# Filler TensorE matmuls at the end of the routing phase, in both layers

A Trainium2 kernel in raw Bass, reviewed for correctness before it was run.

## The reference

~~~python
import jax, jax.numpy as jnp
from jax import lax
import numpy as np
D_MODEL = 1024
BATCH = 1
SEQ = 128
DEPTH = 2
DEC_BATCH = 1
DEC_SEQ = 256
PAST_LEN = 128
GRID_W = 64
N_ATTN_LAYERS = (DEPTH + 1) // 2
N_FOURIER_LAYERS = DEPTH // 2
HEAD_DIM = 64
ATTN_WIDTH = D_MODEL // 2
N_HEADS = ATTN_WIDTH // HEAD_DIM
N_KV_HEADS = N_HEADS // 4
KV_GROUPS = N_HEADS // N_KV_HEADS
KV_WIDTH = N_KV_HEADS * HEAD_DIM
WINDOW = 128
Q_BLOCK = 128
POOL_WINDOWS = (2, 4, 8, 16)
POOL_GROUPS = len(POOL_WINDOWS)
POOL_WIDTH = D_MODEL // 2
POOL_GROUP_DIM = POOL_WIDTH // POOL_GROUPS
MIX_IN_A = ATTN_WIDTH + 2 * KV_WIDTH + POOL_WIDTH
MIX_OUT_A = ATTN_WIDTH + POOL_WIDTH
FOURIER_GROUPS = 4
FOURIER_WIDTH = D_MODEL
FOURIER_GROUP_DIM = FOURIER_WIDTH // FOURIER_GROUPS
N_EXPERT_GROUPS = 4
EXPERTS_PER_GROUP = 4
N_EXPERTS = N_EXPERT_GROUPS * EXPERTS_PER_GROUP
TOP_K = 2
D_EXPERT = D_MODEL // 2
ROPE_THETA = 10000.0
EPS = 1e-6
NEG = -1e30
kernel_name = "hybrid_dit_window_pool_fourier_hmoe_step"
def rmsnorm(x, g):
    xf = x.astype(jnp.float32)
    y = xf * lax.rsqrt(jnp.mean(xf * xf, axis=-1, keepdims=True) + EPS)
    return (y * g.astype(jnp.float32)).astype(x.dtype)
def adaln(cond, w, b):
    m = jax.nn.silu(cond) @ w + b
    return jnp.split(m[:, None, :], 6, axis=-1)
def modulate(x, g, shift, scale):
    return rmsnorm(x, g) * (1 + scale) + shift
def axial_rope(x):
    T = x.shape[1]
    rows = T // GRID_W
    row = jnp.repeat(jnp.arange(rows), GRID_W).astype(jnp.float32)
    col = jnp.tile(jnp.arange(GRID_W), rows).astype(jnp.float32)
    half = HEAD_DIM // 2
    nf = half // 2
    freqs = ROPE_THETA ** (-jnp.arange(nf, dtype=jnp.float32) / nf)
    xf = x.astype(jnp.float32)
    def rot(xh, pos):
        ang = pos[:, None] * freqs[None, :]
        cos = jnp.cos(ang)[None, :, None, :]
        sin = jnp.sin(ang)[None, :, None, :]
        x1, x2 = xh[..., :nf], xh[..., nf:]
        return jnp.concatenate([x1 * cos - x2 * sin, x1 * sin + x2 * cos], axis=-1)
    out = jnp.concatenate([rot(xf[..., :half], row), rot(xf[..., half:], col)], axis=-1)
    return out.astype(x.dtype)
def sink_softmax(s, sink):
    sk = sink.astype(jnp.float32).reshape(1, N_KV_HEADS, KV_GROUPS, 1, 1)
    m = jnp.maximum(jnp.max(s, axis=-1, keepdims=True), sk)
    p = jnp.exp(s - m)
    return p / (jnp.sum(p, axis=-1, keepdims=True) + jnp.exp(sk - m))
def context_attention(q, k, v, sink):
    B, L = q.shape[:2]
    nb = L // Q_BLOCK
    scale = HEAD_DIM ** -0.5
    qb = q.reshape(B, nb, Q_BLOCK, N_KV_HEADS, KV_GROUPS, HEAD_DIM).transpose(1, 0, 2, 3, 4, 5)
    def block(qblk):
        s = jnp.einsum('bqkgd,bskd->bkgqs', qblk, k).astype(jnp.float32) * scale
        p = sink_softmax(s, sink).astype(v.dtype)
        return jnp.einsum('bkgqs,bskd->bqkgd', p, v)
    o = lax.map(block, qb)
    return o.transpose(1, 0, 2, 3, 4, 5).reshape(B, L, ATTN_WIDTH)
def latent_attention(q, k, v, k_ctx, v_ctx, sink):
    B, T = q.shape[:2]
    nb = T // Q_BLOCK
    span = Q_BLOCK + 2 * WINDOW
    scale = HEAD_DIM ** -0.5
    pad = ((0, 0), (WINDOW, WINDOW), (0, 0), (0, 0))
    kp = jnp.pad(k, pad)
    vp = jnp.pad(v, pad)
    qg = q.reshape(B, T, N_KV_HEADS, KV_GROUPS, HEAD_DIM)
    def block(b):
        start = b * Q_BLOCK
        qblk = lax.dynamic_slice_in_dim(qg, start, Q_BLOCK, axis=1)
        kw = lax.dynamic_slice_in_dim(kp, start, span, axis=1)
        vw = lax.dynamic_slice_in_dim(vp, start, span, axis=1)
        qpos = start + jnp.arange(Q_BLOCK)
        kpos = start - WINDOW + jnp.arange(span)
        valid = (kpos[None, :] >= 0) & (kpos[None, :] < T) & (jnp.abs(qpos[:, None] - kpos[None, :]) <= WINDOW)
        s_win = jnp.einsum('bqkgd,bskd->bkgqs', qblk, kw).astype(jnp.float32) * scale
        s_win = jnp.where(valid[None, None, None], s_win, NEG)
        s_ctx = jnp.einsum('bqkgd,bskd->bkgqs', qblk, k_ctx).astype(jnp.float32) * scale
        p = sink_softmax(jnp.concatenate([s_win, s_ctx], axis=-1), sink).astype(v.dtype)
        return (jnp.einsum('bkgqs,bskd->bqkgd', p[..., :span], vw)
                + jnp.einsum('bkgqs,bskd->bqkgd', p[..., span:], v_ctx))
    o = lax.map(block, jnp.arange(nb))
    return o.transpose(1, 0, 2, 3, 4, 5).reshape(B, T, ATTN_WIDTH)
def multiscale_pool(u, pool_w, pool_scale):
    B, T, _ = u.shape
    uf = u.reshape(B, T, POOL_GROUPS, POOL_GROUP_DIM).astype(jnp.float32)
    cs = jnp.concatenate([jnp.zeros((B, 1, POOL_GROUPS, POOL_GROUP_DIM), jnp.float32),
                          jnp.cumsum(uf, axis=1)], axis=1)
    half = jnp.asarray(np.array(POOL_WINDOWS) // 2)[None, :]
    t = jnp.arange(T)[:, None]
    lo = jnp.clip(t - half, 0, T)
    hi = jnp.clip(t + half, 0, T)
    gidx = jnp.arange(POOL_GROUPS)[None, :]
    ssum = cs[:, hi, gidx, :] - cs[:, lo, gidx, :]
    cnt = (hi - lo).astype(jnp.float32)[None, :, :, None]
    pooled = (ssum / cnt - uf).astype(u.dtype)
    y = jnp.einsum('btgc,gcd->btgd', pooled, pool_w)
    return y.reshape(B, T, POOL_WIDTH) * pool_scale
def fourier_mix(u):
    B, T, _ = u.shape
    ug = u.reshape(B, T, FOURIER_GROUPS, FOURIER_GROUP_DIM).astype(jnp.float32)
    f = jnp.fft.fft2(ug, axes=(1, 3), norm='ortho').real
    return f.astype(u.dtype).reshape(B, T, FOURIER_WIDTH)
def attn_pool_project(h, w_in, q_g, k_g):
    B, T, _ = h.shape
    z = h @ w_in
    q, k, v, u = jnp.split(z, [ATTN_WIDTH, ATTN_WIDTH + KV_WIDTH, ATTN_WIDTH + 2 * KV_WIDTH], axis=-1)
    q = rmsnorm(q.reshape(B, T, N_HEADS, HEAD_DIM), q_g)
    k = rmsnorm(k.reshape(B, T, N_KV_HEADS, HEAD_DIM), k_g)
    v = v.reshape(B, T, N_KV_HEADS, HEAD_DIM)
    return q, k, v, u
def hier_moe(h, wg, bg, we, be, w1, w3, w2):
    B, T, D = h.shape
    x = h.reshape(-1, D)
    pg = jax.nn.softmax((x @ wg).astype(jnp.float32) + bg.astype(jnp.float32), axis=-1)
    pg_top, g_idx = lax.top_k(pg, 1)
    le = ((x @ we).astype(jnp.float32) + be.astype(jnp.float32)).reshape(-1, N_EXPERT_GROUPS, EXPERTS_PER_GROUP)
    le_g = jnp.einsum('ng,nge->ne', jax.nn.one_hot(g_idx[:, 0], N_EXPERT_GROUPS, dtype=jnp.float32), le)
    pe = jax.nn.softmax(le_g, axis=-1)
    pe_top, e_idx = lax.top_k(pe, TOP_K)
    wts = pg_top * pe_top / jnp.sum(pe_top, axis=-1, keepdims=True)
    ids = g_idx * EXPERTS_PER_GROUP + e_idx
    comb = jnp.einsum('nk,nke->ne', wts, jax.nn.one_hot(ids, N_EXPERTS, dtype=jnp.float32)).astype(x.dtype)
    h1 = jnp.einsum('nd,edf->nef', x, w1)
    h3 = jnp.einsum('nd,edf->nef', x, w3)
    a = jax.nn.silu(h1) * h3 * comb[:, :, None]
    return jnp.einsum('nef,efd->nd', a, w2).reshape(B, T, D)
def setup_inputs(seed: int = 0) -> dict:
    key = jax.random.key(seed)
    ks = jax.random.split(key, 26)
    n = jax.random.normal
    D = D_MODEL
    return {
        'x_prompt': n(ks[0], (BATCH, SEQ, D), jnp.float32),
        'x_sample': n(ks[1], (DEC_BATCH, DEC_SEQ, D), jnp.float32),
        'cache_k': n(ks[2], (DEC_BATCH, N_ATTN_LAYERS, PAST_LEN, N_KV_HEADS, HEAD_DIM), jnp.float32),
        'cache_v': n(ks[3], (DEC_BATCH, N_ATTN_LAYERS, PAST_LEN, N_KV_HEADS, HEAD_DIM), jnp.float32),
        'c': n(ks[4], (DEC_BATCH, D), jnp.float32),
        'c_ctx': n(ks[5], (D,), jnp.float32),
        'ada_w': n(ks[6], (DEPTH, D, 6 * D), jnp.float32) * (0.5 * D ** -0.5),
        'ada_b': n(ks[7], (DEPTH, 6 * D), jnp.float32) * 0.01,
        'norm_mix': 1.0 + 0.02 * n(ks[8], (DEPTH, D), jnp.float32),
        'norm_ffn': 1.0 + 0.02 * n(ks[9], (DEPTH, D), jnp.float32),
        'a_w_in': n(ks[10], (N_ATTN_LAYERS, D, MIX_IN_A), jnp.float32) * D ** -0.5,
        'a_q_norm': 1.0 + 0.02 * n(ks[11], (N_ATTN_LAYERS, HEAD_DIM), jnp.float32),
        'a_k_norm': 1.0 + 0.02 * n(ks[12], (N_ATTN_LAYERS, HEAD_DIM), jnp.float32),
        'a_sink': 0.5 * n(ks[13], (N_ATTN_LAYERS, N_HEADS), jnp.float32),
        'pool_w': n(ks[14], (N_ATTN_LAYERS, POOL_GROUPS, POOL_GROUP_DIM, POOL_GROUP_DIM), jnp.float32) * POOL_GROUP_DIM ** -0.5,
        'pool_scale': 1.0 + 0.1 * n(ks[15], (N_ATTN_LAYERS, POOL_WIDTH), jnp.float32),
        'a_w_out': n(ks[16], (N_ATTN_LAYERS, MIX_OUT_A, D), jnp.float32) * MIX_OUT_A ** -0.5,
        'f_w_in': n(ks[17], (N_FOURIER_LAYERS, D, FOURIER_WIDTH), jnp.float32) * D ** -0.5,
        'f_w_out': n(ks[18], (N_FOURIER_LAYERS, FOURIER_WIDTH, D), jnp.float32) * FOURIER_WIDTH ** -0.5,
        'router_g_w': n(ks[19], (DEPTH, D, N_EXPERT_GROUPS), jnp.float32) * D ** -0.5,
        'router_g_b': n(ks[20], (DEPTH, N_EXPERT_GROUPS), jnp.float32) * 0.01,
        'router_e_w': n(ks[21], (DEPTH, D, N_EXPERTS), jnp.float32) * D ** -0.5,
        'router_e_b': n(ks[22], (DEPTH, N_EXPERTS), jnp.float32) * 0.01,
        'moe_w1': n(ks[23], (DEPTH, N_EXPERTS, D, D_EXPERT), jnp.float32) * D ** -0.5,
        'moe_w3': n(ks[24], (DEPTH, N_EXPERTS, D, D_EXPERT), jnp.float32) * D ** -0.5,
        'moe_w2': n(ks[25], (DEPTH, N_EXPERTS, D_EXPERT, D), jnp.float32) * D_EXPERT ** -0.5,
    }
def reference(x_prompt, x_sample, cache_k, cache_v, c, c_ctx, ada_w, ada_b, norm_mix, norm_ffn,
              a_w_in, a_q_norm, a_k_norm, a_sink, pool_w, pool_scale, a_w_out, f_w_in, f_w_out,
              router_g_w, router_g_b, router_e_w, router_e_b, moe_w1, moe_w3, moe_w2):
    xp, xs = x_prompt, x_sample
    cond_ctx = c_ctx[None, :]
    new_k, new_v = [], []
    for l in range(DEPTH):
        i = l // 2
        mp = adaln(cond_ctx, ada_w[l], ada_b[l])
        ms = adaln(c, ada_w[l], ada_b[l])
        hp = modulate(xp, norm_mix[l], mp[0], mp[1])
        hs = modulate(xs, norm_mix[l], ms[0], ms[1])
        if l % 2 == 0:
            qp, kp, vp, up = attn_pool_project(hp, a_w_in[i], a_q_norm[i], a_k_norm[i])
            new_k.append(kp)
            new_v.append(vp)
            op = jnp.concatenate([context_attention(qp, kp, vp, a_sink[i]),
                                  multiscale_pool(up, pool_w[i], pool_scale[i])], axis=-1) @ a_w_out[i]
            qs, ks_, vs, us = attn_pool_project(hs, a_w_in[i], a_q_norm[i], a_k_norm[i])
            qs = axial_rope(qs)
            ks_ = axial_rope(ks_)
            os_ = jnp.concatenate([latent_attention(qs, ks_, vs, cache_k[:, i], cache_v[:, i], a_sink[i]),
                                   multiscale_pool(us, pool_w[i], pool_scale[i])], axis=-1) @ a_w_out[i]
        else:
            op = fourier_mix(hp @ f_w_in[i]) @ f_w_out[i]
            os_ = fourier_mix(hs @ f_w_in[i]) @ f_w_out[i]
        xp = xp + mp[2] * op
        xs = xs + ms[2] * os_
        hp = modulate(xp, norm_ffn[l], mp[3], mp[4])
        hs = modulate(xs, norm_ffn[l], ms[3], ms[4])
        xp = xp + mp[5] * hier_moe(hp, router_g_w[l], router_g_b[l], router_e_w[l], router_e_b[l],
                                   moe_w1[l], moe_w3[l], moe_w2[l])
        xs = xs + ms[5] * hier_moe(hs, router_g_w[l], router_g_b[l], router_e_w[l], router_e_b[l],
                                   moe_w1[l], moe_w3[l], moe_w2[l])
    new_cache_k = jnp.stack(new_k, axis=1)
    new_cache_v = jnp.stack(new_v, axis=1)
    return (xp, xs, new_cache_k, new_cache_v)
_drawn_inputs = setup_inputs
def setup_inputs(seed=0):
    import zlib
    import numpy as np
    out = dict(_drawn_inputs(seed))
    spreads = {}
    factors = {'cache_k': 4.015,
     'cache_v': 3.495,
     'ada_b': 3.368,
     'norm_mix': 2.96,
     'norm_ffn': 3.689,
     'a_q_norm': 8.0,
     'a_k_norm': 3.168,
     'a_sink': 8.0,
     'router_g_b': 7.449,
     'router_e_b': 8.0}
    for name, (base, spread) in spreads.items():
        noise = np.random.default_rng([zlib.crc32(name.encode()), seed]).standard_normal(out[name].shape)
        drawn = base * np.exp(spread * noise) if base else spread * noise
        out[name] = __import__('jax').numpy.asarray(drawn.astype(out[name].dtype))
    for name, factor in factors.items():
        out[name] = (out[name] * factor).astype(out[name].dtype)
    return out
~~~

## The kernel before

This version passed the check below.

Parts that the change does not touch are left out, as marked.

~~~python
from contextlib import ExitStack
import concourse.bass as bass
from concourse import mybir
import numpy as np
F32 = mybir.dt.float32
F32R = mybir.dt.float32r
BF16 = mybir.dt.bfloat16
I32 = mybir.dt.int32
ALU = mybir.AluOpType
ACT = mybir.ActivationFunctionType
AX = mybir.AxisListType
P = 128
D = 1024
KT = D // P
L = 2
SEQ = 128
DEC = 256
TOK = SEQ + DEC
NT = TOK // P
PAST = 128
HD = 64
NH = 8
NKV = 2
AW = NH * HD
KVW = NKV * HD
PW = 512
NPG = 4
POOL_REACH = [(0, SEQ + 8), (SEQ - 8, 2 * SEQ)]
ZW = AW + 2 * KVW + PW
QKW = AW + KVW
NQK = NH + NKV
NE = 16
NG = 4
EPG = 4
DE = 512
FC = DE // P
FG = 4
FD = D // FG
HALF = 512
BLK = 64
PAIRS = 2 * TOK
NPAIR = NE // 2
QUAD = 4 * BLK
HIGH_SPLIT = 768
NQUAD = NE // 4
END_PARTS = [(0, HALF), (HALF, HALF + HALF // 2), (HALF + HALF // 2, D)]
NOV = (PAIRS - NE) // BLK
NTHR = -(-TOK // BLK) - 1
EPS = 1e-6
GRID_W = 64
WINDOW = 128
LOWEST = -3.0e38
NS = 7
SLOT = KT * HALF
ADA_C = 6 * D // HALF
W_IN_COLS = [512, 256, 512]
ADA = [(0, n) for n in range(10)] + [(1, n) for n in (0, 1, 2, 3, 6, 7, 8, 9)] + [(0, 10), (0, 11)] + \
      [(1, n) for n in (4, 5, 10, 11)]
GATE_CHUNKS = (4, 5, 10, 11)
JOINED_BANK = 6
MIX_GATE = [ADA.index((l, 4)) for l in range(L)]
LAST_GATE = [ADA.index((l, 10)) for l in range(L)]
GATES = [n for n in range(len(ADA)) if ADA[n][1] in GATE_CHUNKS]
JOINED = [range(6, 10)]
SUMMED = [range(10, 14), range(14, 18)]
PE_SUMMED = [10, 13]
DVE_SUMMED = [n for g in SUMMED for n in g if n not in PE_SUMMED]
FIRST_OF = {n: g[0] for g in [*JOINED, SUMMED[0]] for n in g}
LAST_OF = {n: g[-1] for g in [*JOINED, *SUMMED] for n in g}
COND_AT = 12
PICK_AT = 16
ADA_TURN = [*range(10), 18, 19, *SUMMED[0], 20, 21, *SUMMED[1], 22, 23]
READ_ONCE = [n for n in ADA_TURN if LAST_OF.get(n, n) == n]
ROW_OF = {n: i % 2 for i, n in enumerate(READ_ONCE)}
def constant_columns():
    out = {}
    p = np.arange(P)
    out["ident"] = np.eye(P)
    out["eps"], out["unused"] = np.full((P, 1), EPS), np.zeros((P, 7))
    out["before"] = (p[:, None] < p[None, :]).astype(float)
    for n in range(2):
        out[f"spread{n}"] = np.tile(((p[:, None] % 32 == n) | (p[:, None] % 32 == n + 2)).astype(float), (1, P))
# ... lines 83 to 124 left out
FH = FD // 2
FEATURE_SLOTS = np.arange(FH)
CTX_T, LAT_T = SEQ // 2 + 1, DEC // 2 + 1
FREQ_SLOTS = np.concatenate([np.arange(0, FH, 2), np.arange(1, FH, 2)])
# ... lines 129 to 158 left out
CONST, N_CONST = places(constant_columns())
ATT, N_ATT = places(attention_columns())
FOUR, N_FOUR = places(fourier_columns())
class Turns:
    def __init__(self, banks):
        self.banks, self.at, self.filled = banks, 0, 0
        self.emptied = {"act": 0, "dve": 0}
        self.last = {}
        self.of = {}
    def fill(self, key, who, bank=None, whole=True):
        if bank is None:
            bank = self.banks[self.at % len(self.banks)]
            self.at += 1
        before = None
# ... lines 173 to 193 left out
    def next_bank(self, i):
        return self.banks[(self.at + i) % len(self.banks)]
    def all_free(self):
        self.at = 0
        self.last = {}
def plan():
# ... lines 200 to 249 left out
    def route(l):
        n = LAST_GATE[l]
        free = [t.next_bank(i) for i in range(3, len(t.banks))] + ([] if l else [7])
        last_tile = [bank for bank in free if bank not in (2, 3)][0:2]
        others = [bank for bank in free if bank not in last_tile]
# ... lines 255 to 317 left out
    t.add(("pooled", NPG - 1), "act")
    t.banks = list(range(JOINED_BANK))
    ada_product(5)
    ada_read(4)
# ... lines 322 to 356 left out
    t.all_free()
    t.banks = list(range(7))
    t.fill(("ada", 20), "dve")
    t.fill(("ada", 21), "dve", bank=7)
# ... lines 361 to 392 left out
def build(nc, x_prompt, x_sample, cache_k, cache_v, ada_w,
# ... lines 394 to 412 left out
    N_WIN = [1, 5, 6]
    N_WOUT = [4 + 3 + 9, 4 + 3 + 10]
    LATE = {n: N_WOUT[1] + 1 + i for i, n in enumerate((18, 19, 13))}
    N_FIN = [N_MIX1 + 2, N_MIX1 + 4]
    N_FOUT = [N_MIX1 + 7, N_MIX1 + 9]
    SECOND = {20: 0, 21: 1, 14: 3, 15: 5, 16: 6, 17: 8, 22: 10, 23: 11}
# ... lines 419 to 428 left out
    R_MIX, R_FFN, R_CCTX, R_C, R_PS = 0, L * KT, 2 * L * KT, 2 * L * KT + KT, 2 * L * KT + 2 * KT
    N_ROWS = R_PS + NPG
    N_BROWS = L * 6 * KT
    ctx = ExitStack()
    with ctx:
        slab_at = (nc.sbuf_base + 31) // 32 * 32
        slab = (nc.sbuf_usable_end - slab_at) // 32 * 32 - 64
        ctx.enter_context(nc.sbuf_tensor("slab", [P, slab // 4], F32))
# ... lines 437 to 445 left out
        def sem(name):
            return ctx.enter_context(nc.semaphore(name))
# ... lines 448 to 450 left out
        T = sb("T", [P, KT, TOK])
        Z = sb("Z", [P, 7424])
        gate_b = sb("gate_b", [P, 2, D])
        special = sb("special", [P, max(N_ATT, N_FOUR)])
        cst = sb("cst", [P, N_CONST])
        before_bf, ones_bf = (sb(f"{k}_bf", [P, P], BF16)[:, :] for k in ("before", "ones"))
        Ms = sb("Ms", [P, NT + 1, NE], BF16)
# ... lines 458 to 482 left out
        PT = Z[:, at:at + 4 * TOK].rearrange("p (b n) -> p b n", b=4)
# ... lines 484 to 487 left out
        PC = sb("PC", [P, NH, P])
# ... lines 489 to 492 left out
        PL = hflat[:, 0:NH * TOK].rearrange("p (h n) -> p h n", h=NH)
        N_BAND = ATT["band_ctx"][0]
        PB = special[:, N_BAND:N_BAND + 6 * TOK].rearrange("p (h n) -> p h n", h=6)
# ... lines 496 to 510 left out
        VW = 2 * FH + 1
        def times(half, row):
            out = []
            for at, n, first in ((0, SEQ, 0), (CTX_T, DEC, SEQ)):
                out.append((half[:, at:at + n // 2 + 1], row[:, first:first + n // 2 + 1], False))
                out.append((half[:, at + 1:at + n // 2], row[:, first + n - 1:first + n // 2:-1], True))
            return out
        v = Z[:, 0:NT * FG * VW].rearrange("p (t g n) -> p t g n", t=NT, g=FG)
        ada_sums = [Z[:, a:a + 8 * HALF].rearrange("p (j c n) -> p j c n", j=4, c=2) for a in (0, NT * FG * VW)]
        def ada_sum(n, c):
            l = [n in g for g in SUMMED].index(True)
            return ada_sums[l][:, n - SUMMED[l][0], c, :]
        at = 0
# ... lines 524 to 531 left out
        CT = zone(NT * QUAD).rearrange("p (t s) -> p t s", t=NT)
# ... lines 533 to 575 left out
        G = rtile(NT, NE)
        ge = rtile(NT, NE)
        MG = rtile(2, NT, NE)
# ... lines 579 to 586 left out
        NSET = NT * (NG + 1)
# ... lines 588 to 595 left out
        assert CONST["spread1"][0] == CONST["spread0"][0] + P
        spread = sb_over("spread", [P, 2, P], F32R, "cst", CONST["spread0"][0])
        def con(name, n=None):
            a, w = CONST[name]
            return cst[:, a:a + w]
        def att(name):
            a, w = ATT[name]
            return special[:, a:a + w]
        def four(name):
            a, w = FOUR[name]
            return special[:, a:a + w]
        ident = con("ident")
        banks = [ctx.enter_context(nc.psum_tensor(f"bank{i}", [P, HALF], F32)) for i in range(8)]
        psA, psH = banks[0:2]
        psX, psD, psK = banks[2:4], banks[4:6], banks[6:8]
        psB = [*psK, *psX, psH, psK[0]]
        psB_end = [*psK, psX[1], psH, psX[0], *psD, *psK]
# ... lines 613 to 711 left out
        def stage_bank(key, e):
            bank, n, who, k, before = turn[key]
            taken[who] += 1
            assert k == taken[who], "an engine empties its banks in the plan's order"
            e.wait_ge(full, n)
            return banks[bank]
        taken = {"act": 0, "dve": 0}
        loads = {small_in: 0, params_in: 0}
# ... lines 720 to 727 left out
        def _(sp):
# ... lines 729 to 747 left out
            early = CONST["eps"][0] + 1
            small_load(sp, cst[:, 0:early], const[:, 0:early], small_in)
            def z_part(j):
                w = KT * W_IN_COLS[0] // 4
# ... lines 752 to 759 left out
            for j in range(1, 4):
                weights(j + 1, before0[j + 1])
                z_part(j)
                if j == 1:
                    sp.dma_start(cst[:, early:], const[:, early:]).then_inc(const_in, 16)
            for n, src in enumerate(before0):
                if n > 4:
# ... lines 767 to 838 left out
        def _(act):
# ... lines 840 to 851 left out
            def ada_product(n):
# ... lines 853 to 857 left out
                if n in GATES:
                    bank, filled = turn[("ada", n)][0:2]
                    act.wait_ge(full, filled)
                    act.activation(gate_row[:, ROW_OF[n], :], banks[bank][:, :], ACT.Identity, scale=con("row_sign"))\
                       .then_inc(gate_high, 1)
                    return
# ... lines 864 to 896 left out
            def first_affine(j, t):
# ... lines 898 to 901 left out
                for k in (2 * j, 2 * j + 1):
                    last = act.activation(T[:, k, t * P:(t + 1) * P], banks[turn[key][0]][:, k % 4 * P:(k % 4 + 1) * P],
                                          ACT.Identity, scale=mcol[:, 0, 0, k, 1, c:c + 1], bias=mcol[:, 0, 0, k, 0, c:c + 1])
                last.then_inc(first_cols["act"], 1)
# ... lines 906 to 918 left out
            def high_part(l, i):
                for hh in range(2):
                    key = ("tokens", l, i, hh)
                    act.wait_ge(full, turn[key][1])
                    for a, e in high_pieces(i, hh):
                        last = act.activation(high(i, a, e), banks[turn[key][0]][:, a - HALF * hh:e - HALF * hh], ACT.Copy)
                    last.then_inc(h_high_out, 1)
            def exps(i, half):
# ... lines 927 to 1052 left out
            for l in range(L):
                if l == 1:
# ... lines 1055 to 1073 left out
                    for g in range(FG):
                        for i in range(NT):
                            if turn[("v", i, g)][2] == "act":
                                b = stage_bank(("v", i, g), act)
                                emptied_inc(act.activation(v[:, i, g, :], b[:, 0:VW], ACT.Copy))
                    middle = banks[turn["fM"][0]]
                    def middle_out(g):
                        act.wait_ge(dve_emptied, turn[("fT", 2 * g)][3])
# ... lines 1082 to 1115 left out
        def _(dve):
# ... lines 1117 to 1136 left out
            def first_affine(j, t):
# ... lines 1138 to 1140 left out
                for k in (2 * j, 2 * j + 1):
                    last = dve.tensor_scalar(T[:, k, t * P:(t + 1) * P], banks[turn[key][0]][:, k % 4 * P:(k % 4 + 1) * P],
                                             mcol[:, 0, 0, k, 1, c:c + 1], mcol[:, 0, 0, k, 0, c:c + 1], ALU.mult, ALU.add)
                last.then_inc(first_cols["dve"], 1)
# ... lines 1145 to 1204 left out
            ROUNDS = [(4, 4, 3, 0, 0, 0), (4, 2, 0, 0, 0, 0)]
            def gated_add(l):
                dve.wait_ge(act_emptied, turn[("gate", MIX_GATE[l] + 1, 1)][3])
                if l == 0:
                    dve.tensor_scalar(minus_ident[:, :], ident, -1.0, None, ALU.mult)
                for hh in range(2):
                    for i in range(NT):
# ... lines 1212 to 1477 left out
            dve.memset(ones_bf, 1.0)
            dve.tensor_copy(spread.rearrange("p k n -> p (k n)"), cst[:, CONST["spread0"][0]:CONST["spread0"][0] + 2 * P])
            dve.wait_ge(params_in, loads[params_in])
            dve.tensor_copy(sink[:, :].rearrange("p (c k) -> p k c", k=NKV), sink_in[:, :].rearrange("p (k c) -> p k c", k=NKV))
# ... lines 1482 to 1601 left out
        def _(pe):
            def begin(key):
                bank, n, who, k, before = turn[key]
                if before is not None:
                    pe.wait_ge(emptied[before[0]], before[1])
                return banks[bank]
            def done_by(*keys):
                for key in keys:
# ... lines 1610 to 1613 left out
            def ada_product(n):
# ... lines 1615 to 1620 left out
                first, ending = FIRST_OF.get(n, n), LAST_OF.get(n, n)
                b = begin(("ada", ending)) if n == first else banks[JOINED_BANK]
                gate = cc in GATE_CHUNKS
                at = COND_AT - 4 * (n - first)
                for k in range(KT):
# ... lines 1626 to 1629 left out
                    last = pe.matmul(b[32 * q:32 * q + 32, :], cond[:, k, at:at + 32], w[:, k, :],
                                     start=(k < 4 and n == first), stop=(k >= 4 and n == ending and not gate),
                                     skip_group_check=True)
                if gate:
                    for q in range(4):
                        r = (l * ADA_C + cc) * 4 + q
                        last = pe.matmul(b[32 * q:32 * q + 32, q * P:(q + 1) * P],
                                         ident[0:N_BROWS, r:r + 1].to_broadcast([N_BROWS, 32]), brows[:, :],
                                         start=False, stop=True, skip_group_check=True)
                last.then_inc(full, 1)
            def gate_read(n, k):
                b = begin(("gate", n, k))
                pe.matmul(b[:, :], spread[:, k, :], gate_row[:, ROW_OF[n], :], start=True, stop=True).then_inc(full, 1)
            def ada_read(n):
                done_by(("ada", n))
# ... lines 1645 to 1648 left out
                else:
                    b = begin(("adaT", n))
                    for q in range(4):
                        last = pe.transpose(b[:, q * P:(q + 1) * P], row[:, q * P:(q + 1) * P], ident)
                    last.then_inc(full, 1)
            def ada(n0, n1):
                for n in range(n0, n1):
                    ada_product(n)
                    if n > n0:
                        ada_read(n - 1)
                ada_read(n1 - 1)
            def norm(s, *tiles):
                for t in tiles:
                    pe.wait_ge(normed, NT * s + t + 1)
                    for q in range(2):
                        b = begin(("norm", s, t, q))
                        for k in range(4):
                            j = 4 * q + k
                            last = pe.transpose(b[:, k * P:(k + 1) * P], h[:, t, j * P:(j + 1) * P], ident)
                        last.then_inc(full, 1)
            def normed_cols(s, t=NT - 1):
                done_by(("norm", s, t, 0), ("norm", s, t, 1))
            def summed_rows(l):
                pe.wait_ge(summed, len([n for g in SUMMED[0:l + 1] for n in g if n in DVE_SUMMED]))
                b = begin(("ada", SUMMED[1][-1])) if l else banks[JOINED_BANK]
                rows_ = [(j, c) for c in range(2) for j, n in enumerate(SUMMED[l]) if n in DVE_SUMMED]
                for i, (j, c) in enumerate(rows_):
                    at = PICK_AT - (4 * j + c)
                    q = i % 4
                    last = pe.matmul(b[32 * q:32 * q + 32, :], pick[:, at:at + 32], ada_sum(SUMMED[l][j], c),
                                     start=(l == 1 and i < 4), stop=(l == 1 and i >= 4), skip_group_check=True)
                if l == 1:
                    last.then_inc(full, 1)
                else:
                    ada_product(SUMMED[0][-1])
            def project(l, ns):
                for hh in range(2):
                    w = item(ns[hh])
                    for i in range(NT):
                        b = begin(("out", l, hh, i))
                        if l == 0 and hh == 0:
                            done_by(("oT", i), ("pooled", NPG - 1))
                        for k in range(KT):
                            if l == 1 and (hh, i) == (0, 0):
                                if k % 2 == 0:
                                    done_by(("fT", k))
                                else:
                                    pe.wait_ge(middle_out_done, k // 2 + 1)
                            last = pe.matmul(b[:, :], T[:, k, i * P:(i + 1) * P], w[:, k, :], start=(k == 0), stop=(k == KT - 1))
                        last.then_inc(full, 1)
                        if (l, hh, i) == (1, 0, NT - 1):
                            summed_rows(l)
                        if (l, hh, i) == (1, 1, 0):
                            ada_read(SUMMED[1][-1])
                        if (hh, i) == (1, 1):
                            norm(2 * l + 1, 0)
                norm(2 * l + 1, 1)
                ada_product(LAST_GATE[l])
                tokens(l, 0)
                norm(2 * l + 1, 2)
            def tokens(l, t):
                normed_cols(2 * l + 1, t)
                for hh in range(2):
                    tokens_half(l, t, hh)
            def tokens_half(l, t, hh):
                b = begin(("tokens", l, t, hh))
                for q in range(4):
                    last = pe.transpose(b[:, q * P:(q + 1) * P], T[:, 4 * hh + q, t * P:(t + 1) * P], ident)
                last.then_inc(full, 1)
            def last_tokens(l, hh):
                b = begin(("tokens", l, NT - 1, hh))
                for q in range(4):
                    last = pe.matmul(b[:, q * P:(q + 1) * P], T[:, 4 * hh + q, (NT - 1) * P:NT * P], ident,
                                     start=(q == 0), stop=True, is_transpose=True, skip_group_check=True)
                last.then_inc(full, 1)
            def low_tokens(l, hh):
                b = banks[turn[("tokens", l, NT - 1, hh)][0]]
                pe.wait_ge(h_high_out, 2 * NT * l + 2 * (NT - 1) + hh + 1)
                for a, e in high_pieces(NT - 1, hh):
                    last = pe.matmul(b[:, a - HALF * hh:e - HALF * hh], minus_ident[:, :], high(NT - 1, a, e),
                                     start=False, stop=True, skip_group_check=True)
                last.then_inc(low_full, 1)
            def route(l):
                pe.wait_ge(params_in, loads[params_in])
                logits = begin(("logits", l))
                for t in range(NT):
                    if t == NT - 1:
                        tokens(l, 1)
                    normed_cols(2 * l + 1, t)
                    for k in range(KT):
                        q = k % 4
                        cs = slice(t * P, (t + 1) * P)
                        last = pe.matmul(logits[32 * q:32 * q + 32, cs], router_w[:, l, k, :], T[:, k, cs],
                                         start=(k < 4), stop=(k >= 4), skip_group_check=True)
                last.then_inc(full, 1)
                last_tokens(l, 0)
                done_by(("logits", l))
                b = begin(("router", l))
                for t in range(NT):
                    last = pe.matmul(b[:, t * (NG + NE):(t + 1) * (NG + NE)], lrow[:, t * P:(t + 1) * P], con("quarters"),
                                     start=True, stop=True)
                last.then_inc(full, 1)
                last_tokens(l, 1)
                low_tokens(l, 0)
                n = LAST_GATE[l]
                ada_product(n + 1)
                low_tokens(l, 1)
                done_by(("ada", n))
                gate_read(n, 0)
                b = begin(("rank", l))
                pe.wait_ge(ms_ready, l + 1)
                pe.matmul(b[:, 0:(NT + 1) * NE], before_bf, Ms.rearrange("p t e -> p (t e)"),
                          start=True, stop=False, skip_group_check=True)
                for t in range(NT):
                    later = NT - t
                    last = pe.matmul(b[:, (t + 1) * NE:(NT + 1) * NE], ones_bf,
                                     Ms[:, t, :].unsqueeze(1).to_broadcast([P, later, NE]),
                                     start=False, stop=(t == NT - 1), skip_group_check=True)
                last.then_inc(full, 1)
                if l == 0:
                    summed_rows(0)
                gate_read(n, 1)
                ada_read(n + 1)
            def moe(l):
                s, o = pairs[l], overs[l]
                n0 = n_exp[l]
                for who, k in of_gather[l]:
                    pe.wait_ge(emptied[who], k)
                def first_gather():
                    def products(step, t, part):
                        for k in range(2):
                            j = 2 * step + k
                            rows_ = (high(t, j * P, (j + 1) * P), h_low[:, t, j * P:(j + 1) * P])[part]
                            last = pe.matmul(psX[step][:, k * QUAD:(k + 1) * QUAD], rows_, Sel[:, t, 0:QUAD],
                                             start=(t + part + k == 0), stop=(t == NT - 1 and part == 1),
                                             skip_group_check=True)
                        return last
                    for t in range(NT):
                        pe.wait_ge(s["sel_ready"], t + 1)
                        for part in range(2):
                            if (t, part) == (NT - 1, 1):
                                for early in range(2):
                                    products(1, 0, early)
                                pe.wait_ge(act_emptied, turn[("tokens", l, NT - 1, 1)][3])
                            last = products(0, t, part)
                    last.then_inc(s["gathered"], 1)
                    for t in range(1, NT):
                        for part in range(2):
                            last = products(1, t, part)
                    last.then_inc(s["gathered"], 1)
                def gather(out, k0, k1, w):
                    for k in range(k0, k1):
                        for t in range(NT):
                            for part in range(2):
                                rows_ = (high(t, k * P, (k + 1) * P), h_low[:, t, k * P:(k + 1) * P])[part]
                                last = pe.matmul(out[:, (k - k0) * w:(k - k0 + 1) * w], rows_, Sel[:, t, 0:w],
                                                 start=(t == 0 and part == 0), stop=(t == NT - 1 and part == 1))
                    return last
                def gather_half(n, i):
                    q, step = n // 4, n % 4
                    if step == 0:
                        pe.wait_ge(s["sel_ready"], NT * (q + 1))
                    if n >= 2:
                        pe.wait_ge(s["x_cols"], n - 1)
                    last = gather(psX[step % 2][:, i * QUAD:(i + 1) * QUAD], 2 * step + i, 2 * step + i + 1, QUAD)
                    if i:
                        last.then_inc(s["gathered"], 1)
                def gather_step(n):
                    for i in range(2):
                        gather_half(n, i)
                def up_part(out, b, s0, ws, k0, k1):
                    for k in range(k0, k1):
                        for u, w in enumerate(ws):
                            last = pe.matmul(out[BLK * u:BLK * (u + 1), :], xT[:, b, k, s0 + BLK * u:s0 + BLK * (u + 1)],
                                             w[:, k, :], start=(k == 0), stop=(k == KT - 1), skip_group_check=True)
                    return last
                def middle(s):
                    for k in range(FC):
                        last = pe.transpose(psA[:, k * P:(k + 1) * P], a_s[:, k * P:(k + 1) * P], ident)
                    last.then_inc(s["mid_full"], 1)
                def combine_rows(s, s0, w):
                    for t in range(NT):
                        last = pe.transpose(psK[0][0:w, t * P:(t + 1) * P], CT[:, t, s0:s0 + w], ident)
                    last.then_inc(s["comb_full"], 1)
                def down_columns(w2, k, a, e):
                    if (a, e) == (HALF, D):
                        return w2[:, FC * a:FC * e].rearrange("p (c k n) -> p c k n", c=2, k=FC)[:, :, k, :]
                    return w2[:, FC * a:FC * e].rearrange("p (k n) -> p k n", k=FC)[:, k, :]
                def down(k, n, ws, a, e):
                    for u, w2 in enumerate(ws):
                        out = end_banks[n][BLK * u:BLK * (u + 1), 0:e - a]
                        if (a, e) == (HALF, D):
                            out = out.rearrange("p (c n) -> p c n", c=2)
                        last = pe.matmul(out, aT[:, k, BLK * u:BLK * (u + 1)],
                                         down_columns(w2, k, a, e), start=(k == 0), stop=(k == FC - 1), skip_group_check=True)
                    return last
                def back_columns(s, t, a, e, b, w, bank):
                    for part in range(2):
                        last = pe.matmul(bank[:, 0:e - a], Cs[0:w, b, t * P:(t + 1) * P], ys[0:w, part, a:e],
                                         start=(part == 0), stop=(part == 1))
                    last.then_inc(s["back_full"], 1)
                def back(s, n, b, w, bank):
                    hh = n % 2
                    back_columns(s, n // 2, HALF * hh, HALF * (hh + 1), b, w, bank)
                def pair(p):
                    q, half, b = p // 2, p % 2, p % 2
                    first, last, late = p == 0, p == NPAIR - 1, p >= NPAIR - 2
                    added = (p - 1) * (2 * NT)
                    def arrive(k, half):
                        for n in (n0 + 6 * p + k, n0 + 6 * p + k + 1):
                            if half:
                                if in_halves(n):
                                    pe.wait_ge(arrived_late[n % NS], late_count(n))
                            else:
                                pe.wait_ge(arrived[n % NS], 16 * (n // NS + 1))
                    def arrive_end(k):
                        for u in range(2):
                            pe.wait_ge(arrived_end[k - 2 + u], 16 * (l + 1))
                    def slots(k):
                        return [ring[:, n % NS, :] for n in (n0 + 6 * p + k, n0 + 6 * p + k + 1)]
                    def weights(k):
                        return [w.rearrange("p (k n) -> p k n", k=KT) for w in slots(k)]
                    def first_up(out):
                        arrive(0, 0)
                        pe.wait_ge(s["x_cols"], 1)
                        up_part(out, 0, s0, weights(0), 0, 2)
                        pe.wait_ge(s["x_cols"], 2)
                        up_part(out, 0, s0, weights(0), 2, 4).then_inc(s["up_half"], 1)
                        arrive(2, 0)
                        up_part(psH, 0, s0, weights(2), 0, 4).then_inc(s["up_half"], 1)
                        gather_step(2)
                        gather_step(3)
                        arrive(0, 1)
                        pe.wait_ge(s["x_cols"], 3)
                        up_part(out, 0, s0, weights(0), 4, 6)
                        pe.wait_ge(s["x_cols"], 4)
                        up_part(out, 0, s0, weights(0), 6, 8).then_inc(s["up_full"], 1)
                    def up(out, k):
                        if not first:
# ... lines 1888 to 2021 left out
            for _ in range(2):
                pe.matmul(banks[7][:, :], zeros[:, 0:P], zeros[:, P:P + HALF], start=True, stop=True)
            pe.wait_ge(small_in, loads[small_in])
            pe.wait_ge(cond_rows, 1)
            b = begin("rows")
            pe.transpose(b[:, 0:N_ROWS], rows[:, :], ident[0:N_ROWS, 0:N_ROWS])
            pe.transpose(b[:, P:P + N_BROWS], brows[:, :], ident[0:N_BROWS, 0:N_BROWS])
            pe.transpose(b[:, 2 * P:2 * P + N_ROWS], rows_silu[:, :], ident[0:N_ROWS, 0:N_ROWS]).then_inc(full, 1)
            for _ in range(4):
                pe.matmul(banks[7][:, 0:HALF // 2], zeros[:, 0:P], zeros[:, P:P + HALF // 2], start=True, stop=True)
            pe.wait_ge(cond_ready, 1)
            def norm_part(i, q):
                pe.wait_ge(normed, i + 1)
                b = begin(("norm", 0, i, q))
                for k in range(4):
                    last = pe.transpose(b[:, k * P:(k + 1) * P], h[:, i, (4 * q + k) * P:(4 * q + k + 1) * P], ident)
                last.then_inc(full, 1)
            def z_part(j, i, ks=(0, 1)):
# ... lines 2040 to 2046 left out
                else:
                    pe.wait_ge(first_cols["dve"], 2 * j + 1 + i // 2)
                b = begin(("z", 0, i)) if j == 0 else banks[turn[("z", 0, i)][0]]
                for k in [2 * j + k for k in ks]:
                    last = pe.matmul(b[:, :], T[:, k, i * P:(i + 1) * P], w[:, k, :], start=(k == 0), stop=(k == KT - 1))
                if j == 3:
                    last.then_inc(full, 1)
            def keep_warm(n, w=HALF):
                for _ in range(n):
                    pe.matmul(banks[7][:, 0:w], zeros[:, 0:P], zeros[:, P:P + w], start=True, stop=True)
            ada_product(0)
            keep_warm(1, HALF // 2)
# ... lines 2059 to 2090 left out
            def pooled_map(g):
                done_by(("pool", g))
                b = begin(("pooled", g))
                pe.matmul(b[:, 0:TOK], pool_ws[:, g, :], pooled[:, g % 2, :], start=True, stop=True).then_inc(full, 1)
            ada_product(4)
            pe.wait_ge(special_in, 16)
            done_by(("z", 2, 2))
            for g in range(NPG):
                b = begin(("pool", g))
                cs = slice(U0 + g * P, U0 + (g + 1) * P)
                pe.matmul(b[:, 0:SEQ], z[:, 0, cs], att("band_ctx")[:, g * P:(g + 1) * P], start=True, stop=True)
                bl = att("band_lat").rearrange("p (g s t) -> p g s t", g=NPG, s=2)
                for q, (a, e) in enumerate(POOL_REACH):
                    last = pe.matmul(b[:, SEQ + a:SEQ + e], z[:, 1 + q, cs], bl[:, g, q, a:e],
                                     start=(q == 0), stop=(q == 1), skip_group_check=True)
                last.then_inc(full, 1)
                if g > 0:
# ... lines 2108 to 2115 left out
            for i in range(NT):
                pe.transpose(b[:, i * P:(i + 1) * P], qk[:, i, AW:QKW], ident)
            pe.transpose(b[:, TOK:TOK + PAST], ckT_in[:, :], ident).then_inc(full, 1)
            for cc in range(NH // 2):
                b = begin(("qT", cc))
                for i in range(NT):
                    last = pe.transpose(b[:, i * P:(i + 1) * P], qk[:, i, cc * P:(cc + 1) * P], ident)
                last.then_inc(full, 1)
            done_by("kT")
            def scores(i, half):
                for n in range(4 * half, 4 * half + 4):
# ... lines 2127 to 2132 left out
                    keys = kT[rows_, 0:SEQ] if i == 0 else kT[rows_, SEQ:TOK + PAST]
                    pe.matmul(b[:, 0:keys.shape[1]], q, keys, start=True, stop=True).then_inc(full, 1)
            def values(i, half):
                pe.wait_ge(p_ready, 2 * i + half + 1)
                keys = [0] if i == 0 else [1, 2, NT]
                ob = begin(("oT", i))
                def turn_head(n):
                    b = begin(("PT", i, n))
                    for k in range(len(keys)):
                        last = pe.transpose(b[:, k * P:(k + 1) * P], heads(i, n, n + 1)[:, 0, k * P:(k + 1) * P], ident)
                    last.then_inc(full, 1)
                def products(n):
                    done_by(("PT", i, n + 1))
                    for k, kt in enumerate(keys):
                        for kv in range(NKV):
# ... lines 2148 to 2150 left out
                            last = pe.matmul(out, vals, PT[:, (n + kv) % 4, k * P:(k + 1) * P],
                                             start=(k == 0), stop=(k == len(keys) - 1), skip_group_check=True)
                    last.then_inc(pv_done, 1)
                a = 4 * half
# ... lines 2155 to 2205 left out
            for g in range(FG):
                done_by(("uT", 2 * g))
                for i in range(NT):
                    b = begin(("v", i, g))
                    sums, differences = (uT[:, 2 * g + n, i * P:(i + 1) * P] for n in range(2))
                    pe.matmul(b[:, 0:FH + 1], sums, four("sums"), start=True, stop=False, skip_group_check=True)
                    pe.matmul(b[:, 1 + FH // 2:1 + FH], differences, four("odd"), start=False, stop=True, skip_group_check=True)
                    pe.matmul(b[:, 1 + FH:VW], differences, four("sines"), start=True, stop=True).then_inc(full, 1)
            done_by(("v", NT - 1, FG - 1), ("v", NT - 2, FG - 1))
            tl = four("time_lat").rearrange("p (s c t) -> p s c t", s=2, c=2)
            def along_tokens(out, g, a, e, part):
                pe.matmul(out[:, 0:CTX_T], v[:, 0, g, a:e], four("time_ctx")[:, part * CTX_T:(part + 1) * CTX_T],
                          start=True, stop=True, skip_group_check=True)
                for q in range(2):
                    last = pe.matmul(out[:, CTX_T:CTX_T + LAT_T], v[:, 1 + q, g, a:e], tl[:, q, part, :],
                                     start=(q == 0), stop=(q == 1), skip_group_check=True)
                return last
            b = begin("fM")
# ... lines 2224 to 2232 left out
NAMES = ["x_prompt", "x_sample", "cache_k", "cache_v", "c", "c_ctx", "ada_w", "ada_b", "norm_mix",
# ... lines 2234 to 2236 left out
def kernel(**inputs):
# ... lines 2238 to 2271 left out
    for name, a in arrays.items():
        args.append(nc.dram_tensor(f"in_{name}", a.shape, F32, kind="ExternalInput").ap())
    outs = {"y_prompt": (1, SEQ, D), "y_sample": (1, DEC, D),
            "new_cache_k": (1, 1, SEQ, NKV, HD), "new_cache_v": (1, 1, SEQ, NKV, HD)}
    for name, shape in outs.items():
        args.append(nc.dram_tensor(name, shape, F32, kind="ExternalOutput").ap())
# ... lines 2278 to 2281 left out
~~~

## The change

The end of `route(l)` leaves TensorE waiting for other engines before `ada_read(n + 1)` can go on. The change adds a helper, `busy(n)`, which issues short fp32 matmuls of the identity against the first 256 constant columns into `banks[7]`, so that the array stays active and its clock does not drop. Layer 0 gets one such matmul, because the summed rows already fill part of the wait, and layer 1 gets three. The products are never read.

~~~diff
--- before.py
+++ after.py
@@ -1767,9 +1767,13 @@
                 last.then_inc(full, 1)
                 if l == 0:
                     summed_rows(0)
                 gate_read(n, 1)
+                busy(3 if l else 1)
                 ada_read(n + 1)
+            def busy(n):
+                for _ in range(n):
+                    pe.matmul(banks[7][:, 0:2 * P], ident, cst[:, 0:2 * P], start=True, stop=True)
             def moe(l):
                 s, o = pairs[l], overs[l]
                 n0 = n_exp[l]
                 for who, k in of_gather[l]:
~~~

## The check

The check is the build for the chip, then a run in the instruction-level simulator with its race detector on. The run must end, and the outputs must be finite and agree with the reference within bounds. The ways it can end:

A. it passes
B. a data race: two accesses to the same memory (SBUF, PSUM or DRAM) that nothing orders, a PSUM bank conflict among them
C. a semaphore race: a wait that different increments can meet, or an increment or clear that is not ordered with a wait and can change what the wait sees
D. deadlock or hang: instructions wait on each other for ever, whether the build finds the cycle, the simulator stops, or the run times out
E. NaN or inf turns up in an output or on the way
F. wrong values: finite, but they differ from the reference by more than the check allows
G. a read of memory that was never written or still holds another tile's data, or an access out of bounds
H. the build refuses the kernel: no space, an operand or instruction that the hardware rules do not allow, or a check of the builder such as low-precision accumulation
I. the chip stops the program with an error

## The review, before the run

**Operands.** `ident` and `cst[:, 0:2 * P]` are both F32 with 128 partitions. From the visible part of `constant_columns`, columns 0 to 255 hold ident (128), eps (1), unused (7) and the start of `before`, all finite. The in-place float32r rewrite, `dve.tensor_copy(spread..., cst[:, CONST["spread0"][0]...])`, starts at column 264, so it does not touch the range read. The second load, `cst[:, early:]`, precedes the build of `before_bf`. PE reads `before_bf` in the rank product just before `busy`, after `ms_ready`. Safe.

**Shape and legality.** The output is 256 fp32 columns in one bank, with `start=True, stop=True`. This is the same form as `keep_warm`. `busy` is a closure defined before `route` is called. Safe.

**Semaphores.** `busy` increments nothing and waits for nothing, so no count moves. No deadlock or semaphore race can come from it. The missing wait is also the danger: a planned fill goes through `begin(key)`, which waits for the bank's previous reader where the plan records one, and `busy` writes `banks[7]` without that.

**Bank 7, layer 1, `busy(3)`.** The plan sets `t.banks = list(range(7))`, so turns never reach bank 7. The visible explicit use is `t.fill(("ada", 21), "dve", bank=7)`. That product is a mix gate. It is consumed through `ada_read`, which begins with `done_by(("ada", n))`, before `gated_add(1)`, `norm(3, ...)` and `route(1)`. The `route` plan adds no bank 7 here (`[] if l`). The next user of `psK[1]` in `moe` is a PE write, in program order. Probably safe.

**Bank 7, layer 0, `busy(1)`.** The plan's `route` says `free = [t.next_bank(i) for i in range(3, len(t.banks))] + ([] if l else [7])`. In layer 0, `t.banks` is `range(6)`, so `free` is three turn banks plus bank 7. Two become `last_tile` and the remaining two become `others`. All four are set aside for fills inside this same phase, so bank 7 is live PSUM in `route(0)`.

What holds it when `busy(1)` runs? At `ada_product(n + 1)` the phase needs four banks: the two halves of the last token tile, the router result, and the gate product ("ada", 19). That matches the size of `free`.
- If turn banks 2 and 3 are both among the three, `last_tile` is [x, 7], and bank 7 holds ("tokens", 0, 2, 1). ACT empties that bank. PE's visible wait for it, `pe.wait_ge(act_emptied, turn[("tokens", l, NT - 1, 1)][3])`, comes only in `first_gather`, after `busy`.
- Otherwise `others` is [y, 7]. In fill order the router would take y and ("ada", 19) would take 7. That product is read by ACT into `gate_row` and emptied by DVE. PE's wait for it is the `done_by(("ada", n))` in `ada_read(n + 1)`, the line directly after `busy`.
- If bank 7 held rank or gate (18, 1), its reader is also not awaited before `busy`.
- Only the router is clearly covered: DVE reads it before `ms_ready`, which PE has waited for.

In the likely placements the filler therefore writes columns 0 to 255 with `start=True` while ACT or DVE may still have to read them. The PSUM page of the Trainium skill says a TensorE write and another engine's access to one bank and quadrant must be ordered by a semaphore. If the write lands first, half of a gate or token row is replaced by identity products. The values stay finite and wrong, but the race detector should object first.

The left-out lines of `route` in the plan could still give bank 7 to the router alone, or an ACT count awaited by `begin(("gate", 18, 1))` could cover the token read. Those are the ways it passes.

**Least trust:** `busy(1)` in layer 0, placed before the `done_by` of ("ada", 19), on a bank the plan gave to this phase.

Chances: A 0.36, B 0.54, C 0.01, D 0.01, E 0.01, F 0.05, G 0.01, H 0.01, I 0.00.

Forecast: B

## The result

The version failed with a data race.

~~~text
PsumBankConflict: PSUM bank conflict (core 0): DVE READ(bank7) and the earlier PE WRITE(bank7) both use PSUM bank 7, partitions 0-31, and nothing orders them: the earlier instruction is PE instruction #564 and engine DVE is only synchronized with PE instructions through #550. Two engines may not access one 2048-byte PSUM bank within the same 32-partition quadrant at the same time, reads included and whether or not their bytes overlap (here partitions 0-127 on PE and 0-127 on DVE): the bank is one single-ported RAM per partition and the hardware does not arbitrate. On trn2 the NEFF runs to completion and NRT reports TRAINIUM_NC_ERROR_TYPE_PSUM_COLLISION (NRT_EXEC_COMPLETED_WITH_ERR, code 1004), a colliding read can return corrupted data and a colliding Activation or DVE write is mostly dropped; measured for every pairing of a PE write, an Activation read or write and a DVE read or write in one block, clean across quadrants and across banks. Order the two with a semaphore wait, or put them on different banks. (neuron-cc's scheduler fences such pairs, in a pass concourse does not run; Tile serializes the accesses to each PSUM bank.)
Prior Instruction I-3921 :  PE Matmult out=[dt.float32@bank7_set:[[512, 128], [1, 256]]] in=[dt.float32@cst_56_set:[[1118, 128], [1, 256]], dt.float32@cst_56_set:[[1118, 128], [1, 128]]] start_tensor_calc=True stop_tensor_calc=True tile_size=(128, 128) tile_position=(0, 0) 
Current Instruction I-1767 : DVE TensorScalarPtr wait:S[full]>=122 out=[dt.float32r@gate_row_93_set:[[1024, 128], [1, 512]]] in=[dt.float32@bank7_set:[[512, 128], [1, 512]], dt.float32@cst_56_set+520:[[1118, 128], [1, 1]], dt.float32r@gate_row_93_set:[[1024, 128], [1, 512]]] op0=AluOpType.mult reverse0=False op1=AluOpType.add reverse1=False apply_transpose=False is_tensor_scalar_addr=False is_scalar_tensor_tensor=True is_tensor_tensor_scan=False negate_second_output=False  update:S[dve_emptied]++1
~~~

## The repair

A later version passed the same check. Against the failing version:

~~~diff
--- before.py
+++ after.py
@@ -1762,19 +1762,20 @@
                 for t in range(NT):
                     later = NT - t
                     last = pe.matmul(b[:, (t + 1) * NE:(NT + 1) * NE], ones_bf,
                                      Ms[:, t, :].unsqueeze(1).to_broadcast([P, later, NE]),
                                      start=False, stop=(t == NT - 1), skip_group_check=True)
                 last.then_inc(full, 1)
                 if l == 0:
                     summed_rows(0)
                 gate_read(n, 1)
-                busy(3 if l else 1)
+                if l == 1:
+                    busy(3)
                 ada_read(n + 1)
             def busy(n):
                 for _ in range(n):
                     pe.matmul(banks[7][:, 0:2 * P], ident, cst[:, 0:2 * P], start=True, stop=True)
             def moe(l):
                 s, o = pairs[l], overs[l]
                 n0 = n_exp[l]
                 for who, k in of_gather[l]:
                     pe.wait_ge(emptied[who], k)
~~~

## Why

**The fault.** `busy` writes `banks[7][:, 0:2 * P]` with `start=True` and waits for nothing. In layer 0 the plan still has bank 7 in use: its `route` ends `free` with `([] if l else [7])`. In the code shown, a planned fill of a bank opens with `begin(key)`, which waits for the bank's previous reader where the plan records one. The filler skips that wait, and in `route(0)` it stands before the line that would have supplied one.

**The two instructions.** The earlier one has `cst` columns 0 to 127 and 0 to 255 as inputs and 256 columns of bank 7 as output. That is the form of `pe.matmul(banks[7][:, 0:2 * P], ident, cst[:, 0:2 * P], ...)`; `keep_warm` reads `zeros` instead.

The later one is a DVE instruction that reads all 512 columns of bank 7, combines them with `gate_row` in place, and increments `dve_emptied`. So it is DVE's emptying of a gate product.

**Which gate product.** The `gate_row` output has no offset, so it is row 0. `READ_ONCE` comes out as 0, 1, 2, 3, 4, 5, 9, 18, 19, 13, 20, 21, 17, 22, 23. The gates with `ROW_OF` 0 are therefore 4, 19, 20 and 23. `LAST_GATE[0]` is 18, so `ada_product(n + 1)` in `route(0)` makes product 19. Gate 4 belongs to the layer-0 mix phase, before `route(0)`. Gates 20 and 23 belong to layer 1, where the repaired version keeps its fillers and passes. That leaves ("ada", 19).

**The order on PE in `route(0)`.**
1. `ada_product(n + 1)` fills bank 7 with product 19.
2. `low_tokens(l, 1)`, `gate_read(n, 0)` and the rank products follow.
3. `summed_rows(0)` runs, and ends in `ada_product(13)`.
4. `gate_read(n, 1)` follows.
5. `busy(1)` writes bank 7.
6. `ada_read(n + 1)` starts with `done_by(("ada", n))`, the wait for product 19 to be emptied.

The wait in step 6 comes one line too late to protect the bank from step 5.

The numbers fit. Counting back from the filler as #564: `gate_read(n, 1)` is #563, eight products of `ada_product(13)` are #555 to #562, and four `summed_rows` products are #551 to #554. The last rank product, which carries `then_inc(full, 1)`, is then #550. DVE is ordered behind PE through that point and nothing later. This count assumes one matmul per `k` in `ada_product` and no separately numbered waits; some of those lines are left out.

Product 19 comes before #550 on PE, so DVE's read is ordered after it was written. Nothing orders the read against the filler, in either direction.

**The repair.** `if l == 1: busy(3)` drops the layer-0 call, so the unordered write is gone. That is a cure and not a silencing, since no access is left to conflict; the price is the layer-0 filler. The `busy` helper is unchanged and still has no wait. The three layer-1 fillers stay and pass. This agrees with the plan's printed lines, which give bank 7 to no fill of that layer's `route`, and with ("ada", 21), placed there by `bank=7`, being a mix gate consumed earlier.

**Not settled.** The evidence does not show which fill the value 122 counts, nor whether ACT's read of the same product was exposed too. It does not show which wrong numbers would have reached the outputs, since the run stopped at the conflict.

## On a chip

It can do harm on a chip, whenever the filler lands before or during the read. The Trainium skill's PSUM page says a TensorE write overlapping a VectorE read in one bank and quadrant is not arbitrated: the run ends with status 1004 and the read mostly returns wrong data. By the code, if the filler lands before the read without overlapping it, columns 0 to 255 of the gate product are already replaced by constants.

## The review in hindsight

The review named the fault and chose the right letter. The deciding step was to read `([] if l else [7])` as making bank 7 live in `route(0)`, and then to ask what PE had waited for when `busy(1)` runs. Its second placement, in which `("ada", 19)` would take bank 7, with ACT reading, DVE emptying and the wait only "in `ada_read(n + 1)`, the line directly after `busy`", fits the tool's DVE instruction; ACT's read does not appear in the message. Its closing line also put the least trust on that exact spot.

Its clearance of layer 1 held as well: the repaired version passes with `busy(3)` there.

It left open which fill held bank 7, because the plan's assignments are among the left-out lines. The 0.36 for a pass reflected that and is no flaw in the reasoning.

## What to carry to other kernels

A filler matmul whose result nobody reads is still a PSUM write, and it needs the same ordering against the bank's last reader as a real fill. When filler is added to a kernel with planned banks, look up who owns the chosen bank at that point in every trip. The same helper passed the check in layer 1 and was a conflict in layer 0. Check that the wait for the bank's reader stands before the filler in the engine's program, since one on the next line does not help.
